# A change to a kernel

A Trainium2 kernel in raw Bass. Each change is traced through the code before it is run; then its result is given, and at the end why.

## The inputs

From the reference program:

~~~python
D_MODEL = 1024
BATCH = 1
SEQ = 512
DEPTH = 1
GRID_W = 64
MEM_LEN = 256
EPS = 1e-6
NEG_INF = -1e30
NA_HEADS = 8
NA_WIDTH = D_MODEL // 2
NA_HEAD_DIM = NA_WIDTH // NA_HEADS
NA_WIN_ROWS = 8
NA_WIN_COLS = 16
NA_QBLOCK_COLS = 16
NA_KBLOCK_COLS = NA_QBLOCK_COLS + NA_WIN_COLS
POOL_SIZES = (2, 4, 8, 16)
POOL_WIDTH = D_MODEL // 2
POOL_GROUP = POOL_WIDTH // len(POOL_SIZES)
XA_HEADS = 4
XA_WIDTH = D_MODEL // 2
XA_HEAD_DIM = XA_WIDTH // XA_HEADS
N_BRANCH = 3
IN_COLS = 3 * NA_WIDTH + POOL_WIDTH + XA_WIDTH + N_BRANCH * D_MODEL
PEER_HEADS = 8
PEER_KEYS = 128
PEER_EXPERTS = PEER_KEYS * PEER_KEYS
PEER_QDIM = 256
PEER_TOPK = 16
PEER_CHUNK = 64
kernel_name = 'hybrid_na_pool_memxattn_peer_encoder'
_drawn_inputs = setup_inputs
def setup_inputs(seed: int = 0) -> dict:
    key = jax.random.key(seed)
    ks = jax.random.split(key, 24)
    f32 = jnp.float32
    L = DEPTH
    def nrm(k, shape, scale):
        return jax.random.normal(k, shape, f32) * scale
    def gain(k, shape):
        return 1.0 + 0.05 * jax.random.normal(k, shape, f32)
    return {
        'x': nrm(ks[0], (BATCH, SEQ, D_MODEL), 1.0),
        'mem': nrm(ks[1], (BATCH, MEM_LEN, D_MODEL), 1.0),
        'mix_norm_g': gain(ks[2], (L, D_MODEL)),
        'mem_norm_g': gain(ks[3], (L, D_MODEL)),
        'w_in': nrm(ks[4], (L, D_MODEL, IN_COLS), D_MODEL ** -0.5),
        'gate_b': nrm(ks[5], (L, N_BRANCH * D_MODEL), 0.1),
        'w_mem_kv': nrm(ks[6], (L, D_MODEL, 2 * XA_WIDTH), D_MODEL ** -0.5),
        'na_q_g': gain(ks[7], (L, NA_HEAD_DIM)),
        'na_k_g': gain(ks[8], (L, NA_HEAD_DIM)),
        'na_rpb': nrm(ks[9], (L, NA_HEADS, 2 * NA_WIN_ROWS - 1, 2 * NA_WIN_COLS - 1), 0.5),
        'pool_w': nrm(ks[10], (L, len(POOL_SIZES), POOL_GROUP, POOL_GROUP), POOL_GROUP ** -0.5),
        'pool_scale': gain(ks[11], (L, POOL_WIDTH)),
        'xa_q_g': gain(ks[12], (L, XA_HEAD_DIM)),
        'xa_k_g': gain(ks[13], (L, XA_HEAD_DIM)),
        'w_branch_na': nrm(ks[14], (L, NA_WIDTH, D_MODEL), NA_WIDTH ** -0.5),
        'w_branch_pool': nrm(ks[15], (L, POOL_WIDTH, D_MODEL), POOL_WIDTH ** -0.5),
        'w_branch_xa': nrm(ks[16], (L, XA_WIDTH, D_MODEL), XA_WIDTH ** -0.5),
        'w_out': nrm(ks[17], (L, D_MODEL, D_MODEL), D_MODEL ** -0.5),
        'ffn_norm_g': gain(ks[18], (L, D_MODEL)),
        'peer_w_q': nrm(ks[19], (L, D_MODEL, PEER_HEADS * PEER_QDIM), D_MODEL ** -0.5),
        'peer_sub_keys': nrm(ks[20], (L, PEER_HEADS, 2, PEER_KEYS, PEER_QDIM // 2), (PEER_QDIM // 2) ** -0.5),
        'peer_u': nrm(ks[21], (L, PEER_EXPERTS, D_MODEL), D_MODEL ** -0.5),
        'peer_v': nrm(ks[22], (L, PEER_EXPERTS, D_MODEL), 0.5),
    }
def setup_inputs(seed=0):
    import zlib
    import numpy as np
    out = dict(_drawn_inputs(seed))
    spreads = {}
    factors = {'mem_norm_g': 3.691,
     'na_q_g': 3.702,
     'na_k_g': 3.868,
     'xa_q_g': 5.034,
     'xa_k_g': 4.423,
     'pool_scale': 3.396}
    for name, (base, spread) in spreads.items():
        noise = np.random.default_rng([zlib.crc32(name.encode()), seed]).standard_normal(out[name].shape)
        drawn = base * np.exp(spread * noise) if base else spread * noise
        out[name] = jnp.asarray(drawn.astype(out[name].dtype))
    for name, factor in factors.items():
        out[name] = (out[name] * factor).astype(out[name].dtype)
    return out
~~~

## The kernel

This version passes the check below. Parts that the changes do not touch are left out, as marked.

~~~python
import numpy as np
import concourse.bass as bass
from concourse import mybir
from concourse.alu_op_type import AluOpType as ALU
F32 = mybir.dt.float32
F32R = mybir.dt.float32r
U32 = mybir.dt.uint32
ACT = mybir.ActivationFunctionType
AX_X = mybir.AxisListType.X
P = 128
D = 1024
KD = D // P
T = 512
TT = T // P
M = 256
MT = M // P
# ... lines 17 to 20 left out
GRID_R, GRID_C = 8, 64
NA_H, NA_D = 8, 64
XA_H, XA_D = 4, 128
QCOLS, KCOLS, WCOLS = 16, 32, 16
# ... lines 25 to 28 left out
PAD = 8
HEADS, KEYS, TOPK = 8, 128, 16
HP = 2 * HEADS
TB = 32
NTB = T // TB
GC = 4
CHUNKS = KEYS
GROUPS = CHUNKS // GC
HALF = 512
# ... lines 38 to 43 left out
def held(eng, *waits):
    for sem, value in waits:
        at_least(eng, sem, value)
    eng.nop(nofuse=True)
def sbuf(nc, name, shape, dtype, kb):
    return nc.alloc_sbuf_tensor_at(name, shape, dtype, offset=BASE + int(kb * KB))
def bank4(bank):
    return bank[:].rearrange("p (a b) -> p a b", a=4)
N_KV, N_MIX, N_GATE, N_OUT, N_WQ = 2, 5, KD, 2, 4
FIRST_GATE = N_KV + N_MIX
FIRST_OUT = FIRST_GATE + N_GATE
# ... lines 55 to 60 stand in the diff
def count_pieces():
    pieces, done, ready, first = [], [], {}, []
    n = 0
    for load in range(LOADS):
        first.append(len(pieces))
        banks = MT if load < N_KV else 3 if is_gate(load) else TT
        for k in range(KD):
            pieces.append((load, k))
            if k == KD - 1:
                for i in range(banks):
                    n += 1
# ... lines 72 to 81 left out
    return pieces, done, ready, first + [len(pieces)]
PIECES, PIECE_DONE, BANK_READY, FIRST_PIECE = count_pieces()
def piece_source(mem_, p):
    load, k = PIECES[p]
# ... lines 86 to 91 left out
    load, k = PIECES[p]
# ... lines 93 to 96 left out
def round_piece(act, mem_, sem, p):
# ... lines 98 to 101 left out
    act.activation(mem_["wr_part"][:, p % PARTS, 0:src.shape[1]], src, ACT.Copy).then_inc(sem["w_rounded"], 1)
# ... lines 103 to 106 left out
    src = piece_source(mem_, p)
    n = src.shape[1]
    pool.tensor_tensor(mem_["wl_part"][:, p % PARTS, 0:n], src, mem_["wr_part"][:, p % PARTS, 0:n].bitcast(F32),
                       ALU.subtract).then_inc(sem["w_split"], 1)
def load_weights(sp, sem, mem_, io, n):
    if n >= 2:
        last = FIRST_PIECE[n - 1] - (3 if is_gate(n - 2) else 0)
        sp.wait_ge(sem["w_split"], last)
    src = io["w"][n]
    sp.dma_start(mem_["wring"][:, n % 2, 0:src.shape[1]], src).then_inc(sem["w_loaded"][n % 2], 16)
def three_passes(pe, out, a, b, start, stop):
# ... lines 118 to 131 stand in the diff
    dve.tensor_tensor(tmp, bank4(bank), gain.unsqueeze(2).to_broadcast([P, 4, P]),
                      ALU.mult).then_inc(sem[name + "_gained"], 1)
    dve.wait_ge(sem[name + "_gained"], n + 1)
# ... lines 135 to 142 stand in the diff
XA_PAIRS = TT * XA_H // 2
PAIRS = XA_PAIRS + NJ * NA_H // 2
def stage_attend(nc, sem, mem_, io):
    bank, ident = mem_["bank"], mem_["ident"]
    prod_bank, turn_bank, score_bank = bank[0:4], bank[4:6], bank[6:8]
    out_bank, pool_bank = bank[0:2], bank[2:4]
    x = mem_["xbuf"]
    nraw, kvmem, vna, vsh = mem_["nraw"], mem_["kvmem"], mem_["vna"], mem_["vsh"]
    qkxT, kmT, yT, bias = mem_["qkxT"], mem_["kmT"], mem_["yT"], mem_["bias"]
    ppad, pooled = mem_["ppad"], mem_["yT"][:, 1]
    xn = (mem_["xnr"], mem_["xnl"])
    memn = (mem_["memnr"], mem_["memnl"])
# ... lines 155 to 162 left out
    def copied_before(load):
        return MT * min(load, N_KV) + TT * max(load - N_KV, 0)
    STAGES = [(MT * XA_H, XA_D), (TT * NA_H, NA_D), (TT * NA_H, NA_D), (TT * XA_H, XA_D)]
# ... lines 166 to 168 left out
    with nc.Block() as block:
        @block.sync
        def _(sp):
            for i in range(MT):
# ... lines 173 to 175 left out
            for i in range(TT):
                sp.dma_start(x[:, MT + i, :], io["x"][i * P:(i + 1) * P, :]).then_inc(sem["x_loaded"][MT + i], 16)
# ... lines 178 to 180 left out
                load_weights(sp, sem, mem_, io, n)
            for v in range(3):
                sp.wait_ge(sem["turn_ready"], 2 + TT * (v + 1))
                sp.dma_start(bias[:, v], io["bias"][:, v]).then_inc(sem["bias_loaded"][v], 16)
                if v == 0:
                    sp.dma_start(mem_["pool_w"][:], io["pool_w"]).then_inc(sem["pool_loaded"], 16)
            sp.wait_ge(sem["v_copied"], TT)
            sp.dma_start(vsh[0:64, :, :], vna[64:128, 0:3, :]).then_inc(sem["vsh_loaded"], 16)
            sp.dma_start(vsh[64:128, :, :], vna[0:64, 1:4, :]).then_inc(sem["vsh_loaded"], 16)
            for n in (FIRST_GATE, FIRST_GATE + 1):
                load_weights(sp, sem, mem_, io, n)
# ... lines 192 to 201 stand in the diff
                        k = 4 * half + q
                        last = pe.transpose(bank4(turn_bank[n % 2])[:, q, :], x[:, i, k * P:(k + 1) * P], ident)
                    last.then_inc(sem["x_turned"], 1)
            def turn_heads(n):
                stage = 0 if n < 2 else 1 + (n - 2) // TT
                pe.wait_ge(sem["normed"], stage + 1)
                if n >= 2:
                    pe.wait_ge(sem["turn_copied"], n - 1)
                for q in range(4):
                    if n < 2:
                        src = kvmem[:, 0, q % 2, (2 * n + q // 2) * P:(2 * n + q // 2 + 1) * P]
                    else:
                        f = (n - 2) % TT
                        src = nraw[:, stage - 1, q, f * P:(f + 1) * P]
# ... lines 216 to 242 stand in the diff
            def scores(u):
                if u == 0:
                    pe.wait_ge(sem["turn_copied"], TURNS)
                if u >= 2:
                    pe.wait_ge(sem["logits"], u - 1)
                na, i, heads = pair_of(u)
                for e, h in enumerate(heads):
                    if na:
                        rows = slice(64 * (h % 2), 64 * (h % 2) + 64)
                        lhsT = qkxT[rows, 0, h // 2, i * P:(i + 1) * P]
                        rhs = qkxT[rows, 1, h // 2, KEY0[i]:KEY0[i] + M]
# ... lines 254 to 257 left out
            def turn(u):
                pe.wait_ge(sem["probs"], u + 1)
                if u >= 2:
                    pe.wait_ge(sem["probsT_copied"], u - 1)
                for q in range(4):
                    last = pe.transpose(bank4(turn_bank[u % 2])[:, q, :],
                                        mem_["prob"][:, u % 2, q * P:(q + 1) * P], ident)
                last.then_inc(sem["probsT"], 1)
            def values(u):
                pe.wait_ge(sem["probsT_copied"], u + 1)
                if u == 0:
                    pe.wait_ge(sem["prod_copied"], copied_before(FIRST_GATE))
# ... lines 270 to 274 left out
                for e, h in enumerate(heads):
                    for q in range(2):
                        if na:
                            cols = slice(h * NA_D, (h + 1) * NA_D)
# ... lines 279 to 287 left out
            for s in range(PAIRS + 3):
                if s < PAIRS:
                    scores(s)
                if 0 <= s - 2 < PAIRS:
                    turn(s - 2)
# ... lines 293 to 302 left out
        def _(act):
# ... lines 304 to 312 left out
            def copy_products(load):
                for i in range(MT if load < N_KV else TT):
                    act.wait_ge(sem["pe_steps"], BANK_READY[load, i])
                    src = prod_bank[i][:]
                    if load < N_KV:
                        dst = kvmem[:, load, i, :]
                    elif load < N_KV + 3:
                        dst = nraw[:, load - N_KV, i, :]
                    elif load == N_KV + 3:
                        dst = vna[:, i, :]
                    else:
                        dst = ppad[:, i, PAD:PAD + T].rearrange("p (r c) -> p c r", c=GRID_C)
                        src = src.rearrange("p (c r) -> p c r", r=GRID_R)
                    if load == N_KV + 4 and i == 0:
                        act.wait_ge(sem["pads_cleared"], 1)
                    act.activation(dst, src, ACT.Copy).then_inc(sem["prod_copied"], 1)
                    if load == N_KV + 3:
                        act.wait_ge(sem["prod_copied"], copied_before(load) + i + 1)
                        act.sem_inc(sem["v_copied"], 1)
# ... lines 332 to 337 left out
            def copy_turn(n):
                act.wait_ge(sem["turn_ready"], n + 1)
                if n < 2:
                    dst = kmT[:, 2 * n:2 * n + 2, :].rearrange("p a b -> p (a b)")
                else:
                    dst = qkxT[:, (n - 2) // TT, (n - 2) % TT, :]
                act.activation(dst, turn_bank[n % 2][:], ACT.Copy).then_inc(sem["turn_copied"], 1)
            act.wait_ge(sem["eps_set"], 1)
            for i in range(MT):
                square(i)
            for p in range(LAST + LAG):
                if p < LAST:
                    round_piece(act, mem_, sem, p)
                if 1 <= p <= TT:
                    square(MT + p - 1)
                at = PIECES[p - LAG] if p >= LAG else None
                for n, where in enumerate(TURN_AT):
                    if at == where:
# ... lines 356 to 358 left out
                if at and at[1] == ROOT_AT and N_KV <= at[0] < N_KV + 4:
                    root(at[0] - N_KV)
            for s in range(PAIRS + 4):
# ... lines 362 to 372 left out
                if 0 <= u < PAIRS:
# ... lines 374 to 376 left out
                    act.activation(mem_["probT"][:, u % 2, :], turn_bank[u % 2][:],
                                   ACT.Copy).then_inc(sem["probsT_copied"], 1)
                u = s - 4
                if 0 <= u < PAIRS:
# ... lines 381 to 383 left out
                    if na:
                        rows = slice(64 * (heads[0] % 2), 64 * (heads[0] % 2) + 64)
                        dst = yT[rows, 0, heads[0] // 2:heads[0] // 2 + 2, i * P:(i + 1) * P]
                        src = src[rows]
                    else:
                        dst = yT[:, 2, heads[0]:heads[0] + 2, i * P:(i + 1) * P]
                    act.activation(dst, src, ACT.Copy).then_inc(sem["mixed_copied"], 1)
            for g in range(4):
                act.wait_ge(sem["pool_mixed"], g + 1)
                act.activation(yT[:, 1, g, :], pool_bank[g % 2][:], ACT.Copy,
                               scale=mem_["pool_scale"][:, g:g + 1]).then_inc(sem["pool_scaled"], 1)
        @block.gpsimd
        def _(pool):
            for p in range(LAST):
                rest_of_piece(pool, mem_, sem, p)
                if p == FIRST_PIECE[N_KV + 1]:
                    pool.wait_ge(sem["pe_steps"], BANK_READY[N_KV - 1, MT - 1])
                    pool.memset(ppad[:], 0.0).then_inc(sem["pads_cleared"], 1)
            rows = mem_["wsum"]
            step = 0
            for g in range(4):
                pool.wait_ge(sem["prod_copied"], copied_before(N_KV + 4) + g + 1)
                src = ppad[:, g, :]
                lo, hi = 0, T + 2 * PAD
                half = 1
                for level in range(g + 1):
                    shift_lo, shift_hi = (1, 0) if level == 0 else (half // 2, half // 2)
                    lo, hi = lo + shift_lo, hi - shift_hi
                    dst = rows[:, level % 2, :]
                    pool.tensor_tensor(dst[:, lo:hi], src[:, lo - shift_lo:hi - shift_lo],
# ... lines 414 to 416 left out
                    src = dst
                    half *= 2
                w = POOL[g]
                mean = rows[:, g % 2, PAD:PAD + T]
# ... lines 421 to 423 left out
                for e, cols in ((0, slice(0, PAD)), (1, slice(T - PAD, T))):
                    pool.tensor_tensor(mean[:, cols], mean[:, cols], mem_["edge"][:, g, e, :],
# ... lines 426 to 431 left out
                                   ALU.subtract).then_inc(sem["pooled"], 1)
                pool.wait_ge(sem["pooled"], g + 1)
        @block.vector
        def _(dve):
            tmp = mem_["tmp"]
            source = [kvmem[:, 0], nraw[:, 0], nraw[:, 1], nraw[:, 2]]
            need = [MT, copied_before(N_KV + 1), copied_before(N_KV + 2), copied_before(N_KV + 3)]
            def normalise_tile(i):
                dve.wait_ge(sem["x_roots"], i + 1)
                dve.reciprocal(mem_["rstd"][:, i:i + 1], mem_["sd"][:, i:i + 1]).then_inc(sem["x_rstd"], 1)
# ... lines 442 to 453 stand in the diff
                flat = source[s].rearrange("p a b -> p (a b)")
                dve.tensor_tensor(tmp[:, 0:n * dim], flat, flat, ALU.mult).then_inc(sem["squares"], 1)
                dve.wait_ge(sem["squares"], s + 1)
                g0 = GROUP0[s]
                dve.tensor_reduce(mem_["gss"][:, g0:g0 + n], tmp[:, 0:n * dim].rearrange("p (g d) -> p g d", d=dim),
                                  AX_X, ALU.add).then_inc(sem["sums"], 1)
                dve.wait_ge(sem["sums"], s + 1)
            def norm(s):
                n, dim = STAGES[s]
                g0, a0 = GROUP0[s], GAIN0[s]
                dve.wait_ge(sem["roots"], s + 1)
                dve.reciprocal(mem_["grstd"][:, g0:g0 + n], mem_["gsd"][:, g0:g0 + n]).then_inc(sem["grstds"], 1)
                dve.wait_ge(sem["grstds"], s + 1)
                v = source[s].rearrange("p a (h d) -> p (a h) d", d=dim)
                dve.tensor_tensor(v, v, mem_["grstd"][:, g0:g0 + n].unsqueeze(2).to_broadcast([P, n, dim]),
                                  ALU.mult).then_inc(sem["scaled"], 1)
                dve.wait_ge(sem["scaled"], s + 1)
                dve.tensor_tensor(v, v, mem_["gains"][:, a0:a0 + dim].unsqueeze(1).to_broadcast([P, n, dim]),
                                  ALU.mult).then_inc(sem["normed"], 1)
            dve.memset(mem_["eps"][:], NORM_EPS).then_inc(sem["eps_set"], 1)
# ... lines 474 to 485 stand in the diff
                sums(s)
                norm(s)
            def add_mask(v):
                dve.wait_ge(sem["bias_loaded"][v], 16)
                for h in range(NA_H):
                    table = bias[:, v, h, :].rearrange("p (c r) -> p c r", r=GRID_R)
                    last = dve.tensor_tensor(table, table, mem_["mask"][:, v, :].unsqueeze(2)
                                             .to_broadcast([P, KCOLS, GRID_R]), ALU.add)
                last.then_inc(sem["masked"], 1)
            def logits(u):
# ... lines 496 to 528 left out
def stage_merge(nc, sem, mem_, io):
    bank = mem_["bank"]
    gate_bank, branch_bank = bank[0:6], bank[6:8]
    xn = (mem_["xnr"], mem_["xnl"])
# ... lines 533 to 536 left out
    with nc.Block() as block:
# ... lines 538 to 558 left out
        def _(pe):
            for p in range(START, STOP):
                load, k = PIECES[p]
                cc = load - FIRST_GATE
                rows = [w[:, p % PARTS, :] for w in wparts]
                if is_gate(load) and k < KD:
                    banks = gate_bank[3 * (cc % 2):3 * (cc % 2) + 3]
                    if k == 0 and cc >= 2:
                        pe.wait_ge(sem["gates"], 3 * (cc - 1))
                    piece_products(pe, mem_, sem, p, [b[:] for b in banks],
                                   lambda b, n: rows[n][:, b * P:(b + 1) * P], lambda b, n: xn[n][:, k, :])
                elif is_gate(load):
# ... lines 571 to 577 left out
                    for q in range(KW):
                        last = three_passes(pe, branch_bank[job % 2][:], [r[:, q * P:(q + 1) * P] for r in rows],
                                            [t[:, b, q, :] for t in y], q == 0, q == KW - 1)
                    last.then_inc(sem["pe_steps"], 1)
                else:
                    half = load - FIRST_OUT
                    if k == 0 and half == 0:
# ... lines 585 to 587 left out
                    piece_products(pe, mem_, sem, p, [b[:] for b in bank[4 * half:4 * half + 4]],
                                   lambda i, n: merged[n][:, k, i * P:(i + 1) * P], lambda i, n: rows[n])
# ... lines 590 to 605 left out
        def _(dve):
# ... lines 607 to 612 left out
            for job in range(3 * N_GATE):
# ... lines 614 to 616 left out
                dst = merged32[:, cc, :] if b == 0 else tmp[:, b - 1, :]
                if b and cc:
                    dve.wait_ge(sem["merged"], 2 * (cc - 1) + b)
                dve.tensor_tensor(dst, branch_bank[job % 2][:], gate[:, job % 4, :],
                                  ALU.mult).then_inc(sem["gated"], 1)
                dve.wait_ge(sem["gated"], job + 1)
                if b:
                    if b == 2:
                        dve.wait_ge(sem["merged"], 2 * cc + 1)
                    dve.tensor_tensor(merged32[:, cc, :], merged32[:, cc, :], dst,
# ... lines 627 to 634 left out
            for n in range(2 * TT):
                half, i = divmod(n, TT)
                dve.wait_ge(sem["pe_steps"], BANK_READY[FIRST_OUT + half, i])
                part = h[:, i, half * HALF:(half + 1) * HALF]
                dve.tensor_tensor(part, part, bank[4 * half + i][:], ALU.add).then_inc(sem["h_added"], 1)
def stage_query(nc, sem, mem_, io):
    bank, ident = mem_["bank"], mem_["ident"]
    turn_bank = bank[6:8]
# ... lines 643 to 646 left out
    with nc.Block() as block:
# ... lines 648 to 661 left out
        def _(act):
# ... lines 663 to 670 left out
            for p in range(START, STOP + LAG):
# ... lines 672 to 674 left out
                if load >= FIRST_WQ and k == KD - 1:
                    for i in range(4):
                        act.wait_ge(sem["pe_steps"], BANK_READY[load, i])
                        act.activation(qpT[:, 4 * (load - FIRST_WQ) + i, :], bank[4 * ((load - FIRST_WQ) % 2) + i][:],
                                       ACT.Copy).then_inc(sem["query_copied"], 1)
        @block.vector
        def _(dve):
            def split(i):
                for half in range(2):
                    where = (slice(None), slice(4 * half, 4 * half + 4), slice(i * P, (i + 1) * P))
                    split_turned(dve, mem_, sem, "h", turn_bank[half], mem_["ffn_g"][:, 4 * half:4 * half + 4],
                                 hn[0][where], hn[1][where], 2 * i + half)
# ... lines 687 to 698 left out
        def _(pe):
            for i in range(TT):
                pe.wait_ge(sem["h_normed"], i + 1)
                for half in range(2):
                    n = 2 * i + half
                    if n >= 2:
                        pe.wait_ge(sem["h_gained"], n - 1)
                    for q in range(4):
                        k = 4 * half + q
                        last = pe.transpose(bank4(turn_bank[n % 2])[:, q, :],
# ... lines 709 to 711 left out
            for p in range(START, STOP):
                load, k = PIECES[p]
                n = load - FIRST_WQ
                rows = [w[:, p % PARTS, :] for w in wparts]
                if k == 0 and n >= 2:
                    pe.wait_ge(sem["query_copied"], 4 * (n - 1))
                piece_products(pe, mem_, sem, p, [b[:] for b in bank[4 * (n % 2):4 * (n % 2) + 4]],
                               lambda i, e: rows[e][:, i * P:(i + 1) * P], lambda i, e: hn[e][:, k, :])
SELECT_PRE = 12
TABLE_PRE = 4
PRE = SELECT_PRE * TT + TABLE_PRE * (NTB // 2)
LIVE = CHUNKS - PRE
LIVE_GROUPS = LIVE // GC
def hidden_products(pe, mem_, sem, s, c, part=0, parts=1):
# ... lines 726 to 730 left out
    for d in range(part * KD // parts, (part + 1) * KD // parts):
        cols = slice(d * P, (d + 1) * P)
        pe.matmul(out, ur[:, s, cols], hnr[:, d, :], start=(d == 0), stop=False)
        pe.matmul(out, ur[:, s, cols], hnl[:, d, :], start=False, stop=False)
        last = pe.matmul(out, ul[:, s, cols], hnr[:, d, :], start=False, stop=(d == KD - 1))
    if part == parts - 1:
        last.then_inc(sem["hidden"], 1)
def round_u(act, mem_, sem, s, c, loads):
    held(act, (sem["u_loaded"][s], 16 * loads), (sem["hidden"], c + 1))
    act.activation(mem_["ur"][:, s, :], mem_["uraw"][:, s, :], ACT.Copy).then_inc(sem["u_rounded"], 1)
# ... lines 741 to 745 left out
def load_u(sp, mem_, sem, io, s, c):
    sp.dma_start(mem_["uraw"][:, s, :], io["u"][bass.ds(c, 1)].rearrange("a p n -> p (a n)")
                 ).then_inc(sem["u_loaded"][s], 16)
def early_gelu(act, mem_, sem, s, c, half):
    held(act, (sem["hidden"], c + 3), (sem["hid_stored"][s], 16 * half + 16))
    act.activation(mem_["act"][:, s, :], mem_["bank"][s][:], ACT.Gelu).then_inc(sem["gelus"], 1)
def store_and_load(sp, mem_, sem, io, s, c):
# ... lines 753 to 755 left out
    sp.dma_start(io["hid"][bass.ds(c, 1)].rearrange("a p n -> p (a n)"), mem_["act"][:, s, :]
                 ).then_inc(sem["hid_stored"][s], 16)
def stage_select(nc, sem, mem_, io):
    bank, ident = mem_["bank"], mem_["ident"]
    qpT, keysT, selT = mem_["qpT"], mem_["keysT"], mem_["selT"]
    score_bank, turn_bank = bank[2:6], bank[6]
    scores, score, rest = mem_["scores"], mem_["score"], mem_["score_rest"]
    best, where, bestf = mem_["best"], mem_["where"], mem_["wheref"]
# ... lines 764 to 767 left out
    with nc.Block() as block:
        @block.sync
        def _(sp):
            for s in range(2):
                sp.sem_inc(sem["hid_stored"][s], 16)
            with sp.Fori(0, TT) as i:
# ... lines 774 to 776 left out
        def _(pool):
            rest_of_u(pool, mem_, sem, 0, 0)
            with pool.Fori(0, TT) as i:
# ... lines 780 to 782 left out
        def _(pe):
            pe.sem_inc(sem["hidden"], 2)
            pe.wait_ge(sem["keys_loaded"], 16)
            for n in range(4 * TT):
                i, b = divmod(n, 4)
                if n >= 4:
                    pe.wait_ge(sem["scores_copied"], n - 3)
# ... lines 790 to 794 left out
            with pe.Fori(0, TT) as i:
                for k in range(SELECT_PRE):
                    hidden_products(pe, mem_, sem, k % 2, SELECT_PRE * i + k)
                pe.wait_ge(sem["picked"], 3 * i + 3)
                pe.wait_ge(sem["turn_room"], i + 1)
                for n in range(3):
                    last = nc.tensor.transpose(bank4(turn_bank)[:, n, :], pick[:, n, :], ident)
                last.then_inc(sem["picks_turned"], 1)
        @block.scalar
        def _(act):
            act.sem_inc(sem["gelus"], 2)
            act.sem_inc(sem["turn_room"], 1)
            round_u(act, mem_, sem, 0, 0, 1)
            for n in range(4 * TT):
# ... lines 809 to 819 stand in the diff
                    if k == EXP_AFTER:
                        held(act, (sem["top_ready"], i + 1))
                        nc.scalar.activation(mem_["expo"][:], mem_["shifted"][:], ACT.Exp).then_inc(sem["expo_ready"], 1)
# ... lines 823 to 828 stand in the diff
            PER_TILE = 18
            def done(ins):
# ... lines 831 to 837 stand in the diff
                    ins = nc.vector.max(best[:, f, 0:8], score[:, f, :])
                done(ins)
                for f in range(HP):
                    nc.vector.max_index(where[:, f, 0:8], best[:, f, 0:8], score[:, f, :])
                for f in range(HP):
                    ins = nc.vector.match_replace(rest[:, f, :], best[:, f, 0:8], score[:, f, :], low)
                done(ins)
                dve.sem_inc(sem["scores_used"], 1)
                for f in range(HP):
                    ins = nc.vector.max(best[:, f, 8:16], rest[:, f, :])
                done(ins)
                for f in range(HP):
# ... lines 850 to 855 stand in the diff
                done(nc.vector.tensor_tensor(cand[:].rearrange("p h (a b) -> p h a b", a=TOPK), a, b, ALU.add))
                for h in range(HEADS):
                    ins = nc.vector.max(top[:, h, 0:8], cand[:, h, :])
                done(ins)
                for h in range(HEADS):
                    nc.vector.max_index(pos[:, h, 0:8], top[:, h, 0:8], cand[:, h, :])
                for h in range(HEADS):
                    ins = nc.vector.match_replace(crest[:, h, :], top[:, h, 0:8], cand[:, h, :], low)
                done(ins)
                for h in range(HEADS):
# ... lines 866 to 878 left out
                for n in range(2):
                    if n == 0:
                        held(dve, (sem["turn_room"], tile + 1))
# ... lines 882 to 887 left out
                    held(dve, (sem["picked"], 3 * tile + n + 1))
                held(dve, (sem["expo_ready"], tile + 1))
# ... lines 890 to 894 left out
            assert count[0] == PER_TILE
def stage_table(nc, sem, mem_, io):
# ... lines 897 to 899 left out
    STEP = 4
# ... lines 901 to 905 left out
    with nc.Block() as block:
        @block.vector
        def _(dve):
            dve.sem_inc(sem["onehot_room"], 2)
            with dve.Fori(0, NTB // 2) as it:
                for s in range(PER):
                    dve.wait_ge(sem["onehot_room"], PER * it + s + 1)
                    for q in range(STEP):
                        t = bass.ds(it * (2 * TB) + (s * STEP + q), 1)
# ... lines 915 to 920 left out
        def _(pool):
            with pool.Fori(0, NTB // 2) as it:
# ... lines 923 to 925 left out
        def _(pe):
            with pe.Fori(0, NTB // 2) as it:
# ... lines 928 to 938 left out
        def _(act):
            act.sem_inc(sem["table_room"], 4)
            with act.Fori(0, NTB // 2) as it:
                for s in range(PER):
                    k = s // SPREAD
                    c, half = chunk(it, k)
# ... lines 945 to 947 left out
                    if s % SPREAD == SPREAD - 1:
                        early_gelu(act, mem_, sem, k % 2, c, half)
                    waits = [(sem["onehot_room"], PER * it + s + 3)]
                    if s % (PER // 2) == 0:
                        waits.append((sem["table_stored"][2 * s // PER], 16 * it + 16))
                    held(act, *waits)
                    b, t0 = divmod(s * STEP, TB)
                    nc.scalar.activation(block_[:, b, :, t0:t0 + STEP],
                                         bank4(table_bank[s % 4]).rearrange("p t i -> p i t"),
                                         ACT.Copy).then_inc(sem["table_room"], 1)
        @block.sync
        def _(sp):
            for b in range(2):
                sp.sem_inc(sem["table_stored"][b], 16)
            with sp.Fori(0, NTB // 2) as it:
                for b in range(2):
                    for k in range(b * TABLE_PRE // 2, (b + 1) * TABLE_PRE // 2):
                        store_and_load(sp, mem_, sem, io, k % 2, chunk(it, k)[0])
                    sp.wait_ge(sem["table_room"], PER * it + (PER // 2) * (b + 1) + 4)
# ... lines 967 to 975 stand in the diff
    h = mem_["h"]
    vraw, vr, vl = (mem_[n] for n in ("vraw", "vr", "vl"))
    wr, wl, act_, w32, tab = (mem_[n] for n in ("wr", "wl", "act", "w32", "tab"))
    TILES = 2 * TT
    def groups(eng, body):
        for k in range(GC):
            body(0, 0, k, True, "first")
        with eng.Fori(0, (LIVE_GROUPS - 2) // 2) as it:
            for gg in range(2):
                for k in range(GC):
                    body(2 * it + (1 + gg), (1 + gg) % 2, k, True, None)
        for k in range(GC):
            body(LIVE_GROUPS - 1, (LIVE_GROUPS - 1) % 2, k, True, "last live")
        with eng.Fori(0, (GROUPS - LIVE_GROUPS) // 2) as it:
# ... lines 990 to 993 left out
    def place(g, live):
        return g + PRE // GC if live else g - LIVE_GROUPS
    with nc.Block() as block:
        @block.sync
        def _(sp):
            def load(g, par, k, live, edge):
                s, n = k % 2, GC * g + k
                c = GC * place(g, live) + k
                if live and not (edge == "last live" and k >= 2):
                    sp.wait_ge(sem["u_rest"], c + 1)
                    load_u(sp, mem_, sem, io, s, c + 2)
                if not (edge == "first" and k < 2):
                    sp.wait_ge(sem["v_rest"], n - 1)
                sp.dma_start(vraw[:, s, :], io["v"][bass.ds(c, 1)].rearrange("a p n -> p (a n)")
                             ).then_inc(sem["v_loaded"][s], 16)
# ... lines 1009 to 1016 stand in the diff
                                 ).then_inc(sem["hid_loaded"][s], 16)
            groups(sp, load)
            for i in range(TT):
                sp.wait_ge(sem["sum_room"], 4 + TILES * (GROUPS - 1) + 2 * (i + 1))
                sp.dma_start(io["out"][i * P:(i + 1) * P, :], h[:, i, :]).then_inc(sem["stored"], 16)
            sp.wait_ge(sem["stored"], 16 * TT)
        @block.gpsimd
        def _(pool):
            def rest(g, par, k, live, edge):
                if live and not (edge == "last live" and k == GC - 1):
                    rest_of_u(pool, mem_, sem, (k + 1) % 2, GC * place(g, live) + (k + 1))
            for k in range(GC):
                rest(0, 0, k, True, "first")
            with pool.Fori(0, (LIVE_GROUPS - 2) // 2) as it:
# ... lines 1031 to 1033 left out
            for k in range(GC):
                rest(LIVE_GROUPS - 1, 0, k, True, "last live")
        @block.scalar
        def _(act):
            def step(g, par, k, live, edge):
                s, n = k % 2, GC * g + k
                c = GC * place(g, live) + k
                if live and not (edge == "last live" and k == GC - 1):
                    k1 = k + 1
                    round_u(act, mem_, sem, k1 % 2, c + 1, (GC // 2) * place(g, live) + (k1 // 2 + 1))
                waits = [(sem["v_loaded"][s], 16 * (GC // 2) * g + 16 * (k // 2 + 1))]
                if edge != "first":
                    waits.append((sem["summed"], TILES * g))
                held(act, *waits)
                nc.scalar.activation(vr[:, par, k, :], vraw[:, s, :], ACT.Copy).then_inc(sem["v_rounded"], 1)
                if live:
                    waits = [(sem["hidden"], c + 3)]
                    if not (edge == "first" and k < 2):
                        waits.append((sem["weighted"], n + (GC - 1)))
                    held(act, *waits)
# ... lines 1054 to 1056 left out
        def _(dve):
            def add_sum(j, n):
                dve.wait_ge(sem["summed"], n + 1 + TILES)
                i, half = divmod(j, 2)
                part = h[:, i, half * HALF:(half + 1) * HALF]
                nc.vector.tensor_tensor(part, part, sum_bank[j % 4][:], ALU.add).then_inc(sem["sum_room"], 1)
            def step(g, par, k, live, edge):
                s, n = k % 2, GC * g + k
                c = GC * place(g, live) + k
                dve.wait_ge(sem["v_rounded"], n + 1)
                if edge != "first":
# ... lines 1068 to 1070 left out
                if live:
# ... lines 1072 to 1076 left out
                nc.vector.tensor_tensor(w32[:, s, :].rearrange("p (a b) -> p a b", a=NTB),
                                        act_[:, s, :].rearrange("p (a b) -> p a b", a=NTB),
# ... lines 1079 to 1084 left out
                if edge != "first":
                    for j in (2 * k, 2 * k + 1):
                        add_sum(j, TILES * g + (j - TILES))
            dve.sem_inc(sem["sum_room"], 4)
            dve.sem_inc(sem["weighted"], GC)
# ... lines 1090 to 1093 left out
        def _(pe):
            def sum_tile(j, n, par):
                pe.wait_ge(sem["sum_room"], n + 1)
                i, half = divmod(j, 2)
                out = sum_bank[j % 4][:]
                rows, cols = slice(i * P, (i + 1) * P), slice(half * HALF, (half + 1) * HALF)
                for k in range(GC):
                    nc.tensor.matmul(out, wr[:, par, k, rows], vr[:, par, k, cols], start=(k == 0), stop=False)
                    nc.tensor.matmul(out, wr[:, par, k, rows], vl[:, par, k, cols], start=False, stop=False)
                    last = nc.tensor.matmul(out, wl[:, par, k, rows], vr[:, par, k, cols],
                                            start=False, stop=(k == GC - 1))
                last.then_inc(sem["summed"], 1)
            def step(g, par, k, live, edge):
                if live:
                    hidden_products(pe, mem_, sem, k % 2, GC * place(g, live) + k)
                if edge != "first":
                    if k == 0:
                        pe.wait_ge(sem["w_rest"], GC * g)
                        pe.wait_ge(sem["v_rest"], GC * g)
                    for j in (2 * k, 2 * k + 1):
                        sum_tile(j, TILES * g + (j - TILES), 1 - par)
            pe.sem_inc(sem["summed"], TILES)
            groups(pe, step)
            pe.wait_ge(sem["w_rest"], GC * GROUPS)
# ... lines 1118 to 1124 stand in the diff
        turn_copied scored logits maxima exps invs probs probsT probsT_copied mixed mixed_copied pads_cleared
        pool_step pooled pool_mixed pool_scaled squares sums roots grstds scaled masked gates gated merged
        merged_rounded merged_split y_rounded y_split h_loaded h_added keys_loaded query_copied h_squares
        h_roots h_rstd h_normed h_turned h_gained h_rounded h_split scores_ready scores_copied score_ready
        scores_used turn_room top_ready expo_ready picks_turned picked select_step onehot_room onehots
        table_room u_rest v_rest u_rounded v_rounded hidden gelus weighted w_tops w_rest summed sum_room
        stored""".split()
    sem = {n: nc.alloc_semaphore(n) for n in names}
    for n, k in (("x_loaded", NT), ("w_loaded", 2), ("wbr_loaded", 2), ("bias_loaded", 3), ("table_stored", 2),
                 ("u_loaded", 2), ("hid_stored", 2), ("hid_loaded", 2), ("v_loaded", 2), ("tab_loaded", 2)):
        sem[n] = [nc.alloc_semaphore(f"{n}{i}") for i in range(k)]
# ... lines 1136 to 1148 left out
    m["edge"] = m["edge"].rearrange("p (g e t) -> p g e t", g=4, e=2)
# ... lines 1150 to 1153 left out
    at(150, "xbuf", [P, NT, D])
# ... lines 1155 to 1165 left out
    at(142, "kvmem", [P, 2, MT, W])
# ... lines 1167 to 1197 left out
    at(87, "where", [P, HP, TOPK], U32)
# ... lines 1199 to 1208 left out
    at(148, "scores", [P, TT, HP, KEYS])
    at(180, "score", [P, HP, KEYS])
# ... lines 1211 to 1221 left out
    at(80, "tab", [P, 2, NTB, GC * TB])
# ... lines 1223 to 1234 left out
CONSTS = [("ident", P), ("iota", P), ("edge", 4 * 2 * PAD), ("mix_g", KD), ("mem_g", KD), ("ffn_g", KD),
          ("gate_b", 3 * KD), ("pool_scale", KW), ("mask", 3 * KCOLS)]
CONST_COLS = sum(c for _, c in CONSTS)
def host_constants():
    col = np.arange(QCOLS)
    mask = np.zeros((QCOLS, 3, KCOLS), np.float32)
    for v, j in enumerate((0, 1, 3)):
        first = np.clip(j * QCOLS + col - WCOLS // 2, 0, GRID_C - WCOLS)[:, None]
        key = KEY0[j] // GRID_R + np.arange(KCOLS)[None, :]
        mask[:, v] = np.where((key >= first) & (key < first + WCOLS), 0.0, MASKED)
    mask = np.repeat(mask, GRID_R, axis=0).reshape(P, 3 * KCOLS)
    edge = np.ones((4, 2, PAD), np.float32)
    t = np.arange(T)
    for g, w in enumerate(POOL):
        count = np.clip(t + w // 2, 0, T) - np.clip(t - w // 2, 0, T)
        ratio = (w / count).astype(np.float32)
        edge[g] = ratio[:PAD], ratio[-PAD:]
    edge = np.broadcast_to(edge.reshape(1, -1), (P, 4 * 2 * PAD))
    return mask, edge
# ... lines 1254 to 1262 left out
def kernel(x, mem, mix_norm_g, mem_norm_g, w_in, gate_b, w_mem_kv, na_q_g, na_k_g, na_rpb,
# ... lines 1264 to 1275 left out
    def rows(v):
        return np.broadcast_to(arr(v).reshape(1, -1), (P, arr(v).size))
    mask, edge = host_constants()
# ... lines 1279 to 1284 left out
    consts = np.concatenate([
        np.eye(P, dtype=f32), np.broadcast_to(np.arange(P, dtype=f32), (P, P)), edge, per_feature(mix_norm_g),
        per_feature(mem_norm_g), per_feature(ffn_norm_g), per_feature(gate_b), per_feature(pool_scale), mask], axis=1)
    by_column = arr(x).reshape(GRID_R, GRID_C, D).transpose(1, 0, 2).reshape(T, D)
    ins = {
# ... lines 1290 to 1292 left out
        "gains": np.concatenate([rows(na_q_g), rows(na_k_g), rows(xa_q_g), rows(xa_k_g)], axis=1),
# ... lines 1294 to 1301 left out
    parts = [by_rows(arr(w_mem_kv)[0], N_KV), mixer, gates, by_rows(arr(w_out)[0], N_OUT),
# ... lines 1303 to 1309 left out
    io["hid"] = nc.dram_tensor("hidden_spilled", (PRE, P, T), F32, kind="Internal").ap()
    io["table"] = nc.dram_tensor("table_spilled", (P, NTB, KEYS * TB), F32, kind="Internal").ap()
# ... lines 1312 to 1315 left out
~~~

## The check

Each version is built for the chip and then run in the instruction-level simulator with its race detector on. The run must end, and the outputs must be finite and agree with the reference within bounds. A version can fail by a data race, a semaphore race, a deadlock, NaN or inf, wrong values, a read of memory that it has not written, or a refusal by the build. The simulator fills memory that was never written with NaN and refuses most reads of bytes that still belong to an earlier tile.

## Change 1, to the kernel above

~~~diff
--- before.py
+++ after.py
@@ -55,6 +55,7 @@
 FIRST_WQ = FIRST_OUT + N_OUT
 LOADS = FIRST_WQ + N_WQ
 PARTS = 4
+NT = MT + TT
 LAG = PARTS - 1
 def is_gate(load):
     return FIRST_GATE <= load < FIRST_OUT
@@ -118,14 +119,18 @@
     pe.matmul(out, a[0], b[0], start=start, stop=False)
     pe.matmul(out, a[0], b[1], start=False, stop=False)
     return pe.matmul(out, a[1], b[0], start=False, stop=stop)
-def piece_products(pe, mem_, sem, p, banks, lhs, rhs):
+def piece_products(pe, mem_, sem, p, banks, lhs, rhs, free=None):
     load, k = PIECES[p]
     pe.wait_ge(sem["w_split"], p + 1)
     for i, bank in enumerate(banks):
+        if free and k == 0:
+            pe.wait_ge(sem["prod_copied"], free(i))
         last = three_passes(pe, bank, [lhs(i, n) for n in (0, 1)], [rhs(i, n) for n in (0, 1)],
                             k == 0, k == KD - 1)
         if k == KD - 1 or i == len(banks) - 1:
             last.then_inc(sem["pe_steps"], 1)
+HALVES = [(0, 0), (1, 0), (0, 1), (1, 1)] + [(i, half) for i in range(MT, NT) for half in range(2)]
+TILE_AT = [(0, 3), (0, 6), (1, 1), (1, 4)]
 def split_turned(dve, mem_, sem, name, bank, gain, dst_r, dst_l, n):
     tmp = mem_["turned"][:, n % 2, :].rearrange("p (a b) -> p a b", a=4)
     dve.wait_ge(sem[name + "_turned"], n + 1)
@@ -135,8 +140,6 @@
     dve.tensor_copy(dst_r, tmp).then_inc(sem[name + "_rounded"], 1)
     dve.wait_ge(sem[name + "_rounded"], n + 1)
     dve.tensor_tensor(dst_l, tmp, dst_r.bitcast(F32), ALU.subtract).then_inc(sem[name + "_split"], 1)
-KV_LOADS = range(N_KV)
-NT = MT + TT
 TURNS = 2 + 3 * TT
 TURN_AT = [(4, 1), (4, 2), (4, 3), (4, 4), (4, 5), (4, 6), (5, 1), (5, 3), (5, 5), (5, 7),
            (6, 1), (6, 3), (6, 5), (6, 7)]
@@ -192,10 +195,10 @@
             sp.wait_ge(sem["vsh_loaded"], 32)
         @block.tensor
         def _(pe):
-            def turn_tile(i):
-                pe.wait_ge(sem["x_normed"], i + 1)
-                for half in range(2):
-                    n = 2 * i + half
+            def turn_halves(n0, count):
+                for n in range(n0, n0 + count):
+                    i, half = HALVES[n]
+                    pe.wait_ge(sem["x_normed"], i + 1)
                     if n >= 2:
                         pe.wait_ge(sem["x_gained"], n - 1)
                     for q in range(4):
@@ -216,27 +219,26 @@
                     last = pe.transpose(bank4(turn_bank[n % 2])[:, q, :], src, ident)
                 last.then_inc(sem["turn_ready"], 1)
             pe.wait_ge(sem["consts_loaded"], 16)
-            for i in range(MT):
-                turn_tile(i)
-            pe.wait_ge(sem["x_split"], 2 * MT)
+            turn_halves(0, 2 * MT)
             for p in range(LAST):
                 load, k = PIECES[p]
                 rows = [w[:, p % PARTS, :] for w in wparts]
-                if k == 0 and load:
-                    pe.wait_ge(sem["prod_copied"], copied_before(load))
+                free = (lambda i: copied_before(load - 1) + min(i, MT - 1 if load <= N_KV else TT) + 1) if load else None
+                if load == 0 and k in (0, 4):
+                    pe.wait_ge(sem["x_split"], MT if k == 0 else 2 * MT)
                 if load == N_KV and k == 0:
                     pe.wait_ge(sem["x_split"], 2 * NT)
                 if load < N_KV:
                     piece_products(pe, mem_, sem, p, [b[:] for b in prod_bank[0:MT]],
-                                   lambda i, n: memn[n][:, k, i * P:(i + 1) * P], lambda i, n: rows[n])
+                                   lambda i, n: memn[n][:, k, i * P:(i + 1) * P], lambda i, n: rows[n], free)
                 elif load < N_KV + 4:
                     piece_products(pe, mem_, sem, p, [b[:] for b in prod_bank],
-                                   lambda i, n: xn[n][:, k, i * P:(i + 1) * P], lambda i, n: rows[n])
+                                   lambda i, n: xn[n][:, k, i * P:(i + 1) * P], lambda i, n: rows[n], free)
                 else:
                     piece_products(pe, mem_, sem, p, [b[:] for b in prod_bank],
-                                   lambda i, n: rows[n][:, i * P:(i + 1) * P], lambda i, n: xn[n][:, k, :])
-                if load < N_KV and k % 4 == 3:
-                    turn_tile(MT + 2 * load + k // 4)
+                                   lambda i, n: rows[n][:, i * P:(i + 1) * P], lambda i, n: xn[n][:, k, :], free)
+                if (load, k) in TILE_AT:
+                    turn_halves(2 * (MT + TILE_AT.index((load, k))), 2)
                 for n, at in enumerate(TURN_AT):
                     if at == (load, k):
                         turn_heads(n)
@@ -442,12 +444,12 @@
                 dve.wait_ge(sem["x_rstd"], i + 1)
                 dve.tensor_scalar(x[:, i, :], x[:, i, :], mem_["rstd"][:, i:i + 1], None,
                                   ALU.mult).then_inc(sem["x_normed"], 1)
-            def split_tile(i):
+            def split_half(n):
+                i, half = HALVES[n]
                 g, dst, t0 = (mem_["mem_g"], memn, i * P) if i < MT else (mem_["mix_g"], xn, (i - MT) * P)
-                for half in range(2):
-                    where = (slice(None), slice(4 * half, 4 * half + 4), slice(t0, t0 + P))
-                    split_turned(dve, mem_, sem, "x", turn_bank[half], g[:, 4 * half:4 * half + 4],
-                                 dst[0][where], dst[1][where], 2 * i + half)
+                where = (slice(None), slice(4 * half, 4 * half + 4), slice(t0, t0 + P))
+                split_turned(dve, mem_, sem, "x", turn_bank[n % 2], g[:, 4 * half:4 * half + 4],
+                             dst[0][where], dst[1][where], n)
             def sums(s):
                 n, dim = STAGES[s]
                 dve.wait_ge(sem["prod_copied"], need[s])
@@ -474,12 +476,12 @@
             dve.wait_ge(sem["consts_loaded"], 16)
             for i in range(MT):
                 normalise_tile(i)
-            for i in range(MT):
-                split_tile(i)
+            for n in range(2 * MT):
+                split_half(n)
             for i in range(MT, NT):
                 normalise_tile(i)
-            for i in range(MT, NT):
-                split_tile(i)
+            for n in range(2 * MT, 2 * NT):
+                split_half(n)
             dve.wait_ge(sem["gains_loaded"], 16)
             dve.wait_ge(sem["x_split"], 2 * NT)
             for s in range(4):
@@ -809,11 +811,15 @@
                 act.wait_ge(sem["scores_ready"], n + 1)
                 nc.scalar.activation(scores[:, n // 4, 4 * (n % 4):4 * (n % 4) + 4, :], bank4(score_bank[n % 4]),
                                      ACT.Copy).then_inc(sem["scores_copied"], 1)
-            with act.Fori(0, TT) as i:
-                held(act, (sem["scores_used"], i + 1), (sem["scores_copied"], 4 * TT))
-                nc.scalar.activation(score[:], scores[:, bass.ds(i, 1)].rearrange("p a f n -> p (a f) n"),
-                                     ACT.Copy).then_inc(sem["score_ready"], 1)
+                if n == 3:
+                    act.wait_ge(sem["scores_copied"], 4)
+                    nc.scalar.activation(score[:], scores[:, 0], ACT.Copy).then_inc(sem["score_ready"], 1)
+            def turn(i, is_last):
                 for k in range(SELECT_PRE):
+                    if k == SCORE_AFTER and not is_last:
+                        held(act, (sem["scores_used"], i + 1), (sem["scores_copied"], 4 * TT))
+                        nc.scalar.activation(score[:], scores[:, bass.ds(i + 1, 1)].rearrange("p a f n -> p (a f) n"),
+                                             ACT.Copy).then_inc(sem["score_ready"], 1)
                     c = SELECT_PRE * i + k
                     round_u(act, mem_, sem, (k + 1) % 2, c + 1, (SELECT_PRE // 2) * i + ((k + 1) // 2 + 1))
                     early_gelu(act, mem_, sem, k % 2, c, (SELECT_PRE // 2) * i + k // 2)
@@ -823,6 +829,9 @@
                 held(act, (sem["picks_turned"], i + 1))
                 nc.scalar.activation(selT[:, :, bass.ds(i * P, P)], bank4(turn_bank)[:, 0:3, :],
                                      ACT.Copy).then_inc(sem["turn_room"], 1)
+            with act.Fori(0, TT - 1) as i:
+                turn(i, False)
+            turn(TT - 1, True)
         @block.vector
         def _(dve):
             count = [0]
@@ -831,7 +840,6 @@
                 ins.then_inc(sem["select_step"], 1)
                 count[0] += 1
                 held(dve, (sem["select_step"], tile * PER_TILE + count[0]))
-            dve.sem_inc(sem["scores_used"], 1)
             with dve.Fori(0, TT) as tile:
                 held(dve, (sem["score_ready"], tile + 1))
                 for f in range(HP):
@@ -850,6 +858,7 @@
                     ins = nc.vector.max_index(where[:, f, 8:16], best[:, f, 8:16], rest[:, f, :])
                 done(ins)
                 done(nc.vector.tensor_copy(bestf[:], where[:]))
+                held(dve, (sem["scores_copied"], 4 * TT))
                 pair = best[:].rearrange("p (h two) k -> p h two k", two=2)
                 a = pair[:, :, 0, :].unsqueeze(3).to_broadcast([P, HEADS, TOPK, TOPK])
                 b = pair[:, :, 1, :].unsqueeze(2).to_broadcast([P, HEADS, TOPK, TOPK])
@@ -967,9 +976,6 @@
                     sp.dma_start(io["table"][:, bass.ds(2 * it + b, 1), :],
                                  block_[:, b].rearrange("p i t -> p (i t)").unsqueeze(1)
                                  ).then_inc(sem["table_stored"][b], 16)
-            for b in range(2):
-                sp.wait_ge(sem["table_stored"][b], 16 * (NTB // 2) + 16)
-                sp.wait_ge(sem["hid_stored"][b], 16 * (PRE // 2) + 16)
 def stage_experts(nc, sem, mem_, io):
     bank = mem_["bank"]
     hid_bank, sum_bank = bank[0:2], bank[2:6]
@@ -1009,8 +1015,14 @@
                 if k == 0:
                     if edge != "first":
                         sp.wait_ge(sem["weighted"], GC * g)
+                    if edge == "first":
+                        for b in range(2):
+                            sp.wait_ge(sem["table_stored"][b], 16 * (NTB // 2) + 16)
                     sp.dma_start(tab[:, par], io["table"][:, :, bass.ds(place(g, live) * (GC * TB), GC * TB)]
                                  ).then_inc(sem["tab_loaded"][par], 16)
+                if edge == "last live" and k == GC - 1:
+                    for b in range(2):
+                        sp.wait_ge(sem["hid_stored"][b], 16 * (PRE // 2) + 16)
                 if not live:
                     sp.wait_ge(sem["weighted"], n + (GC - 1))
                     sp.dma_start(act_[:, s, :], io["hid"][bass.ds(c, 1)].rearrange("a p n -> p (a n)")
@@ -1118,7 +1130,7 @@
             pe.wait_ge(sem["v_rest"], GC * GROUPS)
             for j in range(TILES):
                 sum_tile(j, TILES * (GROUPS - 1) + j, 1)
-EXP_AFTER = 8
+SCORE_AFTER, EXP_AFTER = 4, 9
 def build(nc, io):
     names = """consts_loaded eps_set x_squares x_roots x_rstd x_normed x_turned x_gained x_rounded x_split
         gains_loaded pool_loaded pe_steps w_rounded w_split prod_copied v_copied vsh_loaded normed turn_ready
~~~

### Trace

1. The diff, hunk by hunk.
- `NT` is defined earlier in the file.
- `piece_products` gains a per-bank wait on `prod_copied` at k == 0. `HALVES` and `TILE_AT` are new.
- `KV_LOADS` and the old `NT` are removed.
- `turn_tile` becomes `turn_halves`, which uses `turn_bank[n % 2]`, `x_normed` and `x_gained`.
- PE loop: the wait on `x_split` is split in two, `free` replaces the whole-load wait, and the x tile turns move.
- `split_half` follows the `HALVES` order, and so do its callers.
- Select, ScalarE: the copy into `score` moves earlier, and the loop is peeled.
- Select, VectorE: the first `scores_used` increment is removed, and a wait on `scores_copied` is added.
- Table: the final waits on `table_stored` and `hid_stored` are removed.
- Experts, SP: those waits reappear later.
- `SCORE_AFTER` = 4 and `EXP_AFTER` = 9.

2. Names. `NT` needs `MT` and `TT`, both defined at the top. `SCORE_AFTER` is read when the stage is traced, after the module has loaded. Any remaining use of `KV_LOADS` would lie in lines that are left out.

3. Halves. n = 0..3 are (0,0), (1,0), (0,1), (1,1). PE and VectorE both use `turn_bank[n % 2]`, and PE waits for `x_gained >= n - 1` before it reuses a bank. `x_split >= 2` means that k 0..3 of both memory tiles are written, which is what pieces (0,0) to (0,3) read. Piece (0,4) waits for 4. Load 2 waits for 12. Both parts of `memn` are covered before each read.

4. Earlier turns. `TILE_AT` gives n0 = 4, 6, 8, 10, each after `x_normed >= i + 1`. VectorE normalises tiles 2 to 5 after splits 0..3. That needs ScalarE's `square(MT + p - 1)` at p = 1..4. ScalarE's p = 4 round can need piece 0 multiplied, and PE does that long before (0,3). No cycle forms.

5. The `free` values.
- Load 1: 0 + min(i,1) + 1 = 1, 2.
- Load 2: 2 + min(i,1) + 1 = 3, 4, 4, 4.
- Load 3: 4 + i + 1 = 5..8.
- Load 6: `copied_before(5)` = 16, so 17..20.

Each value is the count at which ScalarE finished copying bank i of the previous load, and one engine increments `prod_copied` in order. PE writes bank i while ScalarE reads bank i+1, so the banks differ. Can load 6 overwrite something through `ppad` or `vna`? ScalarE writes those, and GpSimd clears `ppad`, behind unchanged waits. The lambda is used inside its own trip, so `load` has the right value.

6. `score` handshake. ScalarE copies tile 0 after `scores_copied >= 4`, which covers `scores[:, 0]`, and `score_ready` becomes 1. In trip i at k = 4 it waits for `scores_used >= i + 1`. With the first increment gone, the value i + 1 now comes from tile i, after `done(ins)` of the last `match_replace`. That is the last read of `score`, because the second round reads `rest`. Trips 0, 1 and 2 copy tiles 1, 2 and 3, and the peeled trip copies none. `score_ready` ends at 4, as tile 3 needs.

7. Can that wait hang? ScalarE in trip i needs VectorE's first phase of tile i. That phase needs `score_ready >= i + 1`, issued in trip i−1. It also needs tile i−1 finished, which requires `expo_ready` from trip i−1 and `turn_room >= i`, from trip i−2. All of these come earlier in ScalarE's stream. The added VectorE wait, `scores_copied >= 16`, is met before ScalarE's loop, and PE's score matmuls wait only for `keys_loaded` and `scores_copied`. The wait precedes the first write of `cand`, which suggests that `cand` lies on `qpT` or `keysT`. The addresses are left out, as are those of `rest`, `best` and `wheref`, which are now written before all the scores are done. The early write of `score` (180 KiB, 8 KiB long) starts where `scores` (148 + 32) ends.

8. Waits removed from the table stage. Four waits go: `table_stored[b] >= 16*8+16` = 144 and `hid_stored[b] >= 16*40+16` = 656, with PRE = 48 + 32 = 80. The stage now ends with the last stores in flight. These are `block_[:, 0]` and `block_[:, 1]` to `io["table"]` and `mem_["act"][:, s, :]` to `io["hid"]` for chunks 78 and 79. The Trainium skill, DMA: Bandwidth & Descriptors, states that only the full semaphore count shows a DMA finished. Whether the end of a block waits for DMAs, the Trainium skill does not say. The removed waits indicate that the passing code did not rely on it.

9. DRAM side. The first read of `io["table"]` is at `edge == "first"`, k = 0, behind both waits for 144. The first read of `io["hid"]` is in the non-live groups, after "last live" k = 3, which waits for 656. Both reads are ordered.

10. SBUF source of the table store. The address of `block_` is left out. SP issues `load_u(c + 2)` and the `vraw[:, 0]` load before the new table wait, and ScalarE writes `vr` after `v_loaded` alone. Whether these overlap `block_` cannot be formed from the printed lines.

11. SBUF source of the hidden store. `early_gelu` writes `mem_["act"][:, s, :]`, and `store_and_load` reads it. The experts stage takes `act_` as `mem_[n]` for "act", which is the same name. Does the first live gelu wait for those stores? For g = 0 and k = 0, 1 the printed waits are `hidden >= c + 3` only, since the `weighted` wait is skipped for `edge == "first" and k < 2`. The activation itself is in lines 1054 to 1056, which are left out. VectorE reads `act_[:, s, :]` afterwards, so it is written there. No `hid_stored` wait is added on ScalarE. SP reaches its `hid_stored` wait only at group LIVE_GROUPS − 1 = 11, far later.

12. Is there an indirect order? `hidden >= 83` follows PE's chunk 80, which follows the u load and round. ScalarE also waits for `v_loaded[0] >= 16`, a DMA issued on SP after the stores. The same skill page warns that completion is not first-in-first-out per issuing engine. It does state that a semaphore increment is a strongly ordered write behind the earlier writes of that SDMA engine. With two 128-partition transfers on all 16 engines, the chip may order them in practice. No semaphore that ScalarE waits on names the stores, however. `table_stored` is waited on by SP, and its path to ScalarE through `tab_loaded`, VectorE and `weighted` is skipped at k < 2. In the passing code, the removed wait for 656 followed by the block boundary was this edge.

13. Weighing. Steps 3 to 7, 9 and the per-bank `free` waits close on printed lines. Step 11 does not close: the DMA read of `act[:, 0]` for chunk 78 and ScalarE's write for chunk 80 have no semaphore edge between them, on any schedule. The overlaps in steps 7 and 10 are possible only. The doubt is whether the detector treats the later `v_loaded` completion, or the block end, as covering the earlier store. The forecast is a data race on `act` at the start of the experts stage.

Verdict before the run: it fails with a data race (chance of passing: 42 in 100).

### Result

The version passed the check.

## Why change 1 passed

A near version failed with a data race:

~~~text
RaceCondition: Single-core race (core 0)
WRITE(cand_rest_116) without proper synchronization with prior op READ(keysT_98) which is PE instruction #2445, but this WRITE is only synchronized with PE instructions through #2412.
Prior Instruction I-5624 :  PE Matmult wait:S[scores_copied]>=9 out=[dt.float32@bank2_set:[[512, 128], [1, 128]]] in=[dt.float32@keysT_98_set:[[2048, 128], [1, 128]], dt.float32@qpT_95_set+384:[[8192, 128], [1, 128]]] start_tensor_calc=True stop_tensor_calc=True tile_size=(128, 128) tile_position=(0, 0) 
[cut]
~~~

From that version to this one:

~~~diff
--- before.py
+++ after.py
@@ -141,5 +141,4 @@
     dve.wait_ge(sem[name + "_rounded"], n + 1)
     dve.tensor_tensor(dst_l, tmp, dst_r.bitcast(F32), ALU.subtract).then_inc(sem[name + "_split"], 1)
-KV_LOADS = range(N_KV)
 TURNS = 2 + 3 * TT
 TURN_AT = [(4, 1), (4, 2), (4, 3), (4, 4), (4, 5), (4, 6), (5, 1), (5, 3), (5, 5), (5, 7),
@@ -860,4 +859,5 @@
                 done(ins)
                 done(nc.vector.tensor_copy(bestf[:], where[:]))
+                held(dve, (sem["scores_copied"], 4 * TT))
                 pair = best[:].rearrange("p (h two) k -> p h two k", two=2)
                 a = pair[:, :, 0, :].unsqueeze(3).to_broadcast([P, HEADS, TOPK, TOPK])
~~~

The early `score` copy was the weakest place. In the kernel before the change, ScalarE raised `score_ready` only after `(sem["scores_copied"], 4 * TT)`, so every VectorE write in the select loop followed PE's score matmuls. Now tile 0 starts after `act.wait_ge(sem["scores_copied"], 4)`, while PE still reads `keysT` for later tiles.

The message shows the overlap: `cand_rest_116`, likely the `match_replace` into `crest`, is written over `keysT_98`. I-5624 waits for `scores_copied>=9`, so n − 3 = 9 and n = 12, which is tile 3 and matches `qpT_95_set+384`. The line `held(dve, (sem["scores_copied"], 4 * TT))` restores the order, because ScalarE's copy 16 follows `scores_ready` 16. The rule comes from the message: a write over bytes that another engine reads must be synchronized with that read, here by a semaphore chain.

The last `hid` stores read `act`. ScalarE waits on `v_loaded[s]` before its live gelu, and SP issues that load after the stores. The Trainium skill, DMA: Bandwidth & Descriptors, states that within one queue of one DMA engine, a later descriptor's completion means the earlier ones have finished reading, and that a 128-partition transfer uses all 16 engines. This likely closes the hazard. No run shows whether the detector credits this or the block end, and the chip was not run.

The trace in hindsight. Step 13 went wrong, on a wait that step 12 had already found. Step 12 found the `v_loaded[0] >= 16` wait, then set it aside: "No semaphore that ScalarE waits on names the stores". That sentence is true as printed, and step 12 allowed that the chip may order the two transfers, but it let the warning about completion order decide. The page gives that warning for transfers on different numbers of engines and for reading what an earlier DMA wrote. The `act` hazard is an overwrite of a DMA's source, and the same page guarantees finished reads on one queue. The printed code shows both transfers issued by `sp`, both rearranged `"a p n -> p (a n)"` over 128 partitions, with the stores first.

Step 13's "no semaphore edge between them, on any schedule" was overstated: the passing version has these lines and no race was reported. Step 8's reading of the removed waits was a guess. Step 7 read the added `scores_copied` wait nearly right (the message names `cand_rest`, not `cand`), and the overlaps that it left open led to no reported race. Step 5's "bank i of the previous load" does not hold for banks 2 and 3 of load 2, because load 1 fills only two banks; their value of 4 is simply the end of load 1's copies. The counts 144, 656, 83 and the `free` values are correct.

To carry over. When a first hand-over to another engine is moved earlier, list what the old, larger wait also ordered, above all buffers placed over inputs that are still being read. When a wait on a store DMA is deferred, separate overwriting its source from reading its destination, and check whether the writer waits on a later DMA of the same queue that uses all 16 engines.
